# A change to a kernel

A Trainium2 kernel in Tile. Each change is traced through the code before it is run; then its result is given, and at the end why.

## The inputs

From the reference program:

~~~python
D_MODEL = 1024
BATCH = 1
SEQ = 1024
DEPTH = 1
LRU_HEADS = 16
LRU_HEAD_DIM = 64
D_LRU = LRU_HEADS * LRU_HEAD_DIM
SC_GROUPS = 8
SC_GROUP_DIM = 64
D_SC = SC_GROUPS * SC_GROUP_DIM
D_MIX = D_LRU + D_SC
D_IN = 2 * D_LRU + 3 * D_SC
LRU_CONV_WIDTH = 4
SC_CONV_WIDTH = 3
RG_C = 8.0
D_FF = 3 * D_MODEL
FFN_CONV_WIDTH = 3
EPS = 1e-6
MLA_HEADS = 4
QK_NOPE_DIM = 128
QK_ROPE_DIM = 64
QK_DIM = QK_NOPE_DIM + QK_ROPE_DIM
V_HEAD_DIM = 128
Q_LORA_RANK = 512
KV_LORA_RANK = 256
MLA_WIDTH = MLA_HEADS * V_HEAD_DIM
ROPE_THETA = 10000.0
Q_BLOCK = 128
POOL_WINDOWS = (2, 4, 8, 16)
POOL_GROUPS = len(POOL_WINDOWS)
POOL_WIDTH = D_MODEL - MLA_WIDTH
POOL_GROUP_DIM = POOL_WIDTH // POOL_GROUPS
MIX_WIDTH = MLA_WIDTH + POOL_WIDTH
IN_SPLITS = (Q_LORA_RANK, KV_LORA_RANK, QK_ROPE_DIM, MLA_WIDTH, POOL_WIDTH, POOL_WIDTH)
IN_WIDTH = sum(IN_SPLITS)
RMS_EPS = 1e-6
LN_EPS = 1e-5
_drawn_inputs = setup_inputs
def setup_inputs(seed=0):
    out = dict(first_inputs(seed))
    for name, value in second_inputs(seed + 1).items():
        if name != "x":
            out[name + "_2"] = value
    return out
def setup_inputs(seed=0):
    import zlib
    import numpy as np
    out = dict(_drawn_inputs(seed))
    spreads = {}
    factors = {'norm1_g': 3.446,
     'lru_ba': 8.0,
     'lru_bx': 8.0,
     'norm2_g': 5.073,
     'final_g': 2.819,
     'q_norm_g_2': 8.0,
     'kv_norm_g_2': 8.0,
     'pool_scale_2': 3.38,
     'ln_b_2': 2.869}
    for name, (base, spread) in spreads.items():
        noise = np.random.default_rng([zlib.crc32(name.encode()), seed]).standard_normal(out[name].shape)
        drawn = base * np.exp(spread * noise) if base else spread * noise
        out[name] = __import__('jax').numpy.asarray(drawn.astype(out[name].dtype))
    for name, factor in factors.items():
        out[name] = (out[name] * factor).astype(out[name].dtype)
    return out
~~~

## The kernel

This version passes the check below. Parts that the changes do not touch are left out, as marked.

~~~python
import math
from contextlib import ExitStack
import numpy as np
import concourse.bass as bass
import concourse.tile as tile
from concourse import mybir
from concourse._compat import with_exitstack
F32 = mybir.dt.float32
F32R = mybir.dt.float32r
BF16 = mybir.dt.bfloat16
I32 = mybir.dt.int32
AF = mybir.ActivationFunctionType
ALU = mybir.AluOpType
ADD, SUB, MUL, MAX = ALU.add, ALU.subtract, ALU.mult, ALU.max
PSUM = bass.MemoryType.PSUM
DRAM = bass.MemoryType.DRAM
P = 128
S = 1024
D = 1024
NT = 8
NU = 35
LEAD = 3
WARM = 18
RMS_EPS = 1e-6
LN_EPS = 1e-5
RG_C = 8.0
ALPHA = 2.0 ** 0.25
QK_SCALE = 192.0 ** -0.5
N_CST = 160
def shape_constants():
    c = np.zeros((P, N_CST), np.float32)
    c[:, 0:P] = np.eye(P, dtype=np.float32)
    f = (np.float64(10000.0) ** (-(np.arange(32) / 32))).astype(np.float32)
    c[:, P] = np.tile(f, 4)
    c[:, 130:146] = 1.0 / np.arange(1, 17, dtype=np.float32)
    return c
def turn_parts(e):
    x = (2.0 ** e / (2 * math.pi)) % 1.0
    parts = []
    for s in (12, 24, 36):
        q = round(x * 2.0 ** s) / 2.0 ** s
        parts.append(q)
        x -= q
    return parts
@with_exitstack
def kernel_body(ctx: ExitStack, tc: tile.TileContext, I, out):
    nc = tc.nc
    V, A, G, PE, SY = nc.vector, nc.scalar, nc.gpsimd, nc.tensor, nc.sync
    up = ctx.enter_context(tc.tile_pool(name="up", bufs=1))
    cp = ctx.enter_context(tc.tile_pool(name="cp", bufs=1))
    pp = ctx.enter_context(tc.tile_pool(name="pp", bufs=1, space=PSUM))
    dp = ctx.enter_context(tc.tile_pool(name="dp", bufs=1, space=DRAM))
    count = [0]
    def U(nm, dt=F32, shape=(P, 1024)):
        count[0] += 1
        return up.tile(list(shape), dt, name=f"{nm}_{count[0]}", tag="U", bufs=NU)
    def HT(nm, dt=F32R):
        count[0] += 1
        return up.tile([P, 8, 512], dt, name=f"{nm}_{count[0]}", tag="H", bufs=4)
    def PS(nm):
        count[0] += 1
        return pp.tile([P, 1024], F32, name=f"{nm}_{count[0]}", tag="ps", bufs=4)
    def small(nm, w, bufs=1, dt=F32):
        count[0] += 1
        return cp.tile([P, w], dt, name=f"{nm}_{count[0]}", tag=nm, bufs=bufs)
    def f(ap):
        return ap.bitcast(F32)
    def split(src, nm, shape=(P, 1024), E=V):
        hi = U(nm + "h", F32R, shape)
        lo = U(nm + "l", F32R, shape)
        A.copy(hi, src)
        E.tensor_tensor(lo, src, f(hi), SUB)
        return hi, lo
    def products(ps, terms, first=True, last=True):
        n = len(terms)
        for j, (l, r) in enumerate(terms):
            PE.matmul(ps, lhsT=l, rhs=r, start=(first and j == 0), stop=(last and j == n - 1))
    def three(l, r, li, ri):
        return [(l[0][li], r[0][ri]), (l[0][li], r[1][ri]), (l[1][li], r[0][ri])]
    cst = cp.tile([P, N_CST], F32, name="cst")
    ident = cst[:, 0:P]
    freq = cst[:, P:P + 1]
    ones = cp.tile([P, P], F32, name="ones")
    ones_r = cp.tile([P, P], F32R, name="ones_r")
    eps = cp.tile([P, 4], F32, name="eps")
    vec = cp.tile([P, 96], F32, name="vec")
    fvec = cp.tile([P, 144], F32, name="fvec")
    sp8 = cp.tile([P, 8], F32, name="sp8")
    nsp8 = cp.tile([P, 8], F32, name="nsp8")
    X = []
    for t in range(NT):
        X.append(U(f"x{t}"))
    def g_bcast(ap, nm):
        t = U(nm)
        SY.dma_start(t, ap.partition_broadcast(P))
        return t
# ... lines 97 to 104 left out
    def vec_load():
        r_lru = I["lru_conv_w"][0].rearrange("j (c p) -> (j c) p", p=P)
        SY.dma_start(rows[0:32, 0, :], r_lru)
        for j, nm in enumerate(("lru_conv_b", "lru_ba", "lru_bx", "lru_lambda")):
            dst, src = rows[32 + 8 * j:40 + 8 * j, 0, :], I[nm][0].rearrange("(c p) -> c p", p=P)
            if nm == "lru_bx":
                SY.dma_start(dst[:, 0:64], src[:, 64:128])
                SY.dma_start(dst[:, 64:128], src[:, 0:64])
            else:
                SY.dma_start(dst, src)
        SY.dma_start(rows[64:76, 0, :], I["sc_conv_w"][0].rearrange("j (c p) -> (j c) p", p=P))
        SY.dma_start(rows[76:80, 0, :], I["q_norm_g_2"].rearrange("(c p) -> c p", p=P))
# ... lines 117 to 121 left out
    def vec_setup():
        ps = PS("vecps")
# ... lines 124 to 131 left out
        V.tensor_scalar(t[0], lam, -1.0, None, MUL)
        V.tensor_tensor(t[1], lam, t[0], MAX)
        A.activation(t[2], t[1], AF.Exp, scale=-1.0)
        V.tensor_scalar(t[1], t[2], 2.0, None, ADD)
# ... lines 136 to 142 left out
        V.tensor_scalar(t[4], t[4], 2.0, None, MUL)
        V.scalar_tensor_tensor(t[4], t[0], 0.0, t[4], MAX, ADD)
        V.tensor_scalar(sp8, t[4], RG_C, None, MUL)
        V.tensor_scalar(nsp8, t[4], -RG_C, None, MUL)
    def lw(j, c):
        k = j * 8 + c
        return vec[:, k:k + 1]
    def vcol(k):
        return vec[:, k:k + 1]
    def fw(j, fi):
        k = j * 48 + fi
        return fvec[:, k:k + 1]
    due = {}
    step = [0]
    def post(delay, fn, front=False):
        due.setdefault(step[0] + delay, []).append(fn)
        if front:
            fronts.append(fn)
    soon, fronts = [], []
    def post_soon(fn):
        if soon:
            soon[-1].insert(0, fn)
        else:
            post(1, fn)
    class Chunk:
        def __init__(self, load, cut, body):
            self.load, self.cut, self.body = load, cut, body
    def w_cols(ap, c0, nm):
        st = {}
        def load():
            st["raw"] = U(nm, F32, (P, 8, P))
            SY.dma_start(st["raw"], ap[:, c0:c0 + P].rearrange("(k p) c -> p k c", p=P))
        def cut():
            st["w"] = split(st.pop("raw"), nm, (P, 8, P))
        return st, load, cut
    def w_rows(ap, r0s, nm):
        st = {}
        def load():
            st["raw"] = []
            for r0 in r0s:
                t = U(nm)
                SY.dma_start(t, ap[r0:r0 + P, :])
                st["raw"].append(t)
        def cut():
            st["w"] = [split(t, nm) for t in st.pop("raw")]
        return st, load, cut
    H = [[None, None], [None, None]]
    def mm_cols(ps, w, n, k0=0, k1=8, c0=0, c1=512):
        terms = []
        for k in range(k0, k1):
            terms += three(w, (H[0][n], H[1][n]), (slice(None), k, slice(None)), (slice(None), k, slice(c0, c1)))
        products(ps[:, n * 512 + c0:n * 512 + c1], terms, k0 == 0, k1 == 8)
    def col_chunk(ap, c0, nm, after, load=None):
        st, ld, cut = w_cols(ap, c0, nm)
        if load is not None:
            ld = lambda: load(st)
        def body(items):
            for it in items:
                it()
            ps = PS(nm)
            mm_cols(ps, st["w"], 0)
            mm_cols(ps, st["w"], 1)
            after(ps)
        ch = Chunk(ld, cut, body)
        ch.st, ch.after, ch.nm = st, after, nm
        return ch
    def mm_rows(ps, y, w, t, halves=(0, 1)):
        terms = [[], []]
        for n in halves:
            li = (slice(None), slice(t * P, (t + 1) * P))
            ri = (slice(None), slice(n * 512, (n + 1) * 512))
            for e in range(len(y)):
                terms[n] += three(y[e], w[e], li, ri)
            products(ps[:, n * 512:(n + 1) * 512], terms[n])
    def add_x(t, ps):
        V.tensor_tensor(X[t], X[t], ps, ADD)
    def row_chunk(ap, r0s, nm, get_y, take):
        st, ld, cut = w_rows(ap, r0s, nm)
        def body(items):
            y = get_y()
            todo = sorted(items, key=lambda it: it not in fronts)
            soon.append(todo)
            for t in range(NT):
                ps = PS(nm)
                mm_rows(ps, y, st["w"], t)
# ... lines 228 to 234 left out
        ch.st, ch.get_y, ch.nm = st, get_y, nm
        return ch
    def rsqrt_col(v, out, tmp):
        A.activation(tmp[:, 0:1], v, AF.Sqrt)
        newton(v, out, tmp)
    def newton(v, out, tmp):
        V.reciprocal(out, tmp[:, 0:1])
        V.tensor_tensor(tmp[:, 1:2], out, v, MUL)
        V.scalar_tensor_tensor(tmp[:, 1:2], tmp[:, 1:2], -0.5, out, MUL, MUL)
        V.scalar_tensor_tensor(out, tmp[:, 1:2], 1.5, out, ADD, MUL)
    class Norm:
        def __init__(self, gB, inplace):
            self.gB, self.inplace, self.st = gB, inplace, {}
            for a in range(2):
                for n in range(2):
                    H[a][n] = HT(f"H{a}{n}")
        def a(self, t):
            xn = U("xn")
            ss = small("ss", 4, 4)
            self.st[t] = (xn, ss)
            A.activation(xn, X[t], AF.Square, accum_out=ss[:, 0:1])
            root = A.activation(ss[:, 1:2], ss[:, 0:1], AF.Sqrt, scale=1.0 / D, bias=eps[:, 0:1])
            V.reciprocal(ss[:, 2:3], ss[:, 1:2])
            return root
        def b(self, t):
            self.b1(t, G)
            self.b2(t)
        def b1(self, t, N):
            ss = self.st[t][1]
            inv, tmp, v = ss[:, 2:3], ss[:, 3:4], ss[:, 0:1]
            N.tensor_scalar(v, v, 1.0 / D, RMS_EPS, MUL, ADD)
            N.tensor_tensor(tmp, inv, v, MUL)
            N.tensor_tensor(tmp, tmp, inv, MUL)
            N.tensor_scalar(tmp, tmp, -0.5, 1.5, MUL, ADD)
            N.tensor_tensor(inv, tmp, inv, MUL)
        def b2(self, t):
            xn, ss = self.st[t]
            dst = X[t] if self.inplace else xn
            V.scalar_tensor_tensor(dst, X[t], ss[:, 2:3], self.gB, MUL, MUL)
            self.st[t] = dst
        def T(self, t):
            self.T1(t)
            self.T2(t)
        def T1(self, t):
            src = self.st[t]
            ps = self.st[t] = PS("T")
            for k in range(8):
                PE.transpose(ps[:, k * P:(k + 1) * P], src[:, k * P:(k + 1) * P], ident)
        def T2(self, t):
            v = self.st.pop(t).rearrange("p (k t) -> p k t", k=8)
            sl = (slice(None), slice(None), slice((t % 4) * P, (t % 4 + 1) * P))
            A.copy(H[0][t // 4][sl], v)
            V.tensor_tensor(H[1][t // 4][sl], v, f(H[0][t // 4][sl]), SUB)
    def transition(tile_t, norm, first, second):
        for t in range(NT):
            tile_t(t)
            norm.a(t)
# ... lines 292 to 308 left out
    def joined(row, gname, inplace, first, second):
        g = {}
        def load():
            row.load()
            first.load()
            second.load()
            g["B"] = g_bcast(gname, "gB")
        def cut():
            row.cut()
            first.cut()
            second.cut()
        def body(items):
            todo = list(items)
            for it in todo:
                it()
            y = row.get_y()
            def tile_t(t):
                ps = PS(row.nm)
                mm_rows(ps, y, row.st["w"], t)
                add_x(t, ps)
            transition(tile_t, Norm(g["B"], inplace), first, second)
# ... lines 330 to 332 left out
    Y = {}
    xc_t, ge_t, gwt = {}, {}, {}
    LOW, HIGH = slice(0, 64), slice(64, 128)
    def gate_weights_load():
        t = gwt["raw"] = U("gates", F32, (P, 8, P))
        for nm, cols in (("lru_wa", (LOW, HIGH)), ("lru_wx", (HIGH, LOW))):
            w = I[nm][0].rearrange("(c two) i j -> two i c j", two=2)
            for rows_, half, col in zip((LOW, HIGH), (0, 1), cols):
                SY.dma_start(t[rows_, :, col], w[half])
    def stacked(src, rows_, nm, shape, twice):
        other = HIGH if rows_ == LOW else LOW
        hi = U(nm + "h", F32R, shape)
        lo = U(nm + "l", F32R, shape) if twice else hi
        A.copy(hi[rows_], src[rows_])
        V.tensor_tensor(lo[other], src[rows_], f(hi[rows_]), SUB)
        if not twice:
            return hi
        A.copy(hi[other], src[rows_])
        V.tensor_tensor(lo[rows_], src[rows_], f(hi[rows_]), SUB)
        return hi, lo
    def gate_weights_cut():
        t = gwt.pop("raw")
        gwt["w"] = [stacked(t, r, "gates", (P, 8, P), True) for r in (LOW, HIGH)]
    def lru_conv(c, ps):
        xc = U("xc")
        A.activation(xc, ps, AF.Identity, bias=vcol(32 + c), scale=lw(3, c))
        for j in range(1, 4):
            V.scalar_tensor_tensor(xc[:, j:], ps[:, :S - j], lw(3 - j, c), xc[:, j:], MUL, ADD)
        xc_t[c] = xc, [stacked(xc, r, "xc", (P, 1024), False) for r in (LOW, HIGH)]
    def lru_gates(c):
        xc, xs = xc_t[c]
        pa, pb = PS("pa"), PS("pb")
        for ps, w, x in zip((pa, pb), gwt["w"], xs):
            for n in range(2):
                ns = slice(n * 512, (n + 1) * 512)
                products(ps[:, ns], [(part[:, c, :], x[:, ns]) for part in w])
        xc_t[c] = xc
        post_soon(lambda: lru_1(c, pa, pb))
    def lru_1(c, pa, pb):
        r, i = U("r"), U("i")
        A.activation(r[LOW], pa[LOW], AF.Sigmoid, bias=vcol(40 + c)[LOW])
        A.activation(i[LOW], pa[HIGH], AF.Sigmoid, bias=vcol(48 + c)[HIGH])
        A.activation(r[HIGH], pb[HIGH], AF.Sigmoid, bias=vcol(40 + c)[HIGH])
        A.activation(i[HIGH], pb[LOW], AF.Sigmoid, bias=vcol(48 + c)[LOW])
        a, b = U("a"), U("b")
        A.activation(b, r, AF.Tanh, scale=sp8[:, c:c + 1])
# ... lines 379 to 383 left out
    def lru_2(c, a, b, i):
        A.activation(b, b, AF.Sqrt)
        V.tensor_tensor(b, b, i, MUL)
        V.tensor_tensor_scan(i, a, b, 0.0, MUL, ADD)
        G.tensor_tensor(i, i, ge_t.pop(c), MUL)
        Y[c] = split(i, f"y{c}")
    def x_chunk(c):
        def after(ps):
            post(1, lambda: lru_conv(c, ps), True)
            post(3, lambda: lru_gates(c))
        return col_chunk(w_in, c * P, f"wx{c}", after)
    def g_chunk(c):
        def gelu(ps):
            ge = U("ge")
            A.activation(ge, ps, AF.Gelu_apprx_tanh)
            ge_t[c] = ge
        return col_chunk(w_in, 1024 + c * P, f"wg{c}", lambda ps: post(1, lambda: gelu(ps)))
    sc_t = {}
    def sc_c_chunk(c):
        def ev(ps):
            t = U("scc")
            A.copy(t, ps)
            sc_t[c] = t
        return col_chunk(w_in, 2560 + c * P, f"wc{c}", lambda ps: post(1, lambda: ev(ps)))
    def sc_x_chunk(c):
        def ev(ps):
            v = sc_t[c]
            V.tensor_tensor(v, v, ps, MUL)
            o = U("sco")
            A.activation(o, v, AF.Copy, scale=vcol(64 + 2 * 4 + c))
            for j in range(1, 3):
                V.scalar_tensor_tensor(o[:, j:], v[:, :S - j], vcol(64 + (2 - j) * 4 + c), o[:, j:], MUL, ADD)
            sc_t[c] = o
        return col_chunk(w_in, 3072 + c * P, f"ws{c}", lambda ps: post(1, lambda: ev(ps)))
    def sc_b_chunk(c):
        def ev(ps):
            o = sc_t.pop(c)
            V.tensor_tensor(o, o, ps, MUL)
            Y[8 + c] = split(o, f"y{8 + c}")
        return col_chunk(w_in, 2048 + c * P, f"wb{c}", lambda ps: post(1, lambda: ev(ps)))
    def o_chunk(j):
        return row_chunk(w_out, [2 * j * P, (2 * j + 1) * P], f"wo{j}",
                         lambda: [Y.pop(2 * j), Y.pop(2 * j + 1)], add_x)
    w_up = I["w_up"][0]
    w_down = I["w_down"][0]
    NF = 24
    ff_t, GY = {}, {}
    def ff_chunk(fi, up_half):
        base = NF if up_half else 0
        def conv(ps):
            o = U("ffc")
            A.activation(o, ps, AF.Copy, scale=fw(2, base + fi))
            for j in range(1, 3):
                V.scalar_tensor_tensor(o[:, j:], ps[:, :S - j], fw(2 - j, base + fi), o[:, j:], MUL, ADD)
            if not up_half:
                A.activation(o, o, AF.Gelu_apprx_tanh)
                ff_t[fi] = o
            else:
                g = ff_t.pop(fi)
                V.tensor_tensor(o, o, g, MUL)
                GY[fi] = split(o, f"gy{fi}")
        return col_chunk(w_up, (base + fi) * P, f"wf{base + fi}", lambda ps: post(1, lambda: conv(ps)))
    def d_chunk(j):
        return row_chunk(w_down, [2 * j * P, (2 * j + 1) * P], f"wd{j}",
                         lambda: [GY.pop(2 * j), GY.pop(2 * j + 1)], add_x)
# ... lines 449 to 451 left out
    def start_load():
        def x_load(t):
            SY.dma_start(X[t], I["x"][0, t * P:(t + 1) * P, :])
# ... lines 455 to 460 left out
        g0.load()
        for t in range(4, NT):
            x_load(t)
        vec_load()
        gate_weights_load()
    def start_body(items):
        with tc.manual_schedule():
            warm = PS("warm")
            for _ in range(WARM):
                PE.matmul(warm[:, 0:P], lhsT=ones, rhs=ones, start=True, stop=True)
            norm = Norm(start_t["g"], False)
            pa, pb = PS(x0.nm), PS(g0.nm)
            for t in range(2):
# ... lines 474 to 523 left out
    chunks.append(Chunk(start_load, lambda: None, start_body))
    order = "X1 G1 C0 X2 X3 G3 G2 S0 X4 G4 B0 O0 C1 X5 G5 S1 X6 G6 B1 O1 X7 G7 C2 O2 S2 B2 O3 O4 C3 S3 B3"
    kinds = {"X": x_chunk, "G": g_chunk, "C": sc_c_chunk, "S": sc_x_chunk, "B": sc_b_chunk, "O": o_chunk}
    for w in order.split():
        chunks.append(kinds[w[0]](int(w[1:])))
    chunks.append(joined(o_chunk(5), I["norm2_g"][0, :], False, ff_chunk(0, False), ff_chunk(0, True)))
    for fi in range(1, NF):
        chunks.append(ff_chunk(fi, False))
        chunks.append(ff_chunk(fi, True))
        if fi >= 2 and fi % 2 == 0 and fi < NF - 2:
            chunks.append(d_chunk(fi // 2 - 1))
    chunks.append(d_chunk(NF // 2 - 2))
# ... lines 536 to 539 left out
    R_d = [dp.tile([P, D], F32, name=f"R{t}") for t in range(NT)]
    def pool_weights():
        t = U("pw", F32, (P, 4, P))
        SY.dma_start(t, I["pool_w_2"].rearrange("g c d -> c g d"))
        post(2, lambda: pw_t.update(w=split(t, "pw", (P, 4, P))))
    def u_chunk(g):
        def ev(ps):
            u, s = U("u"), U("us")
            A.copy(u, ps)
            src, w = u, 1
            o = s
            for lvl in range(g + 1):
                A.copy(o[:, 0:w], src[:, 0:w])
                V.tensor_tensor(o[:, w:], src[:, w:], src[:, :S - w], ADD)
                w *= 2
                if lvl < g:
                    src, o = o, (U("us2") if lvl == 0 else src)
                    if o is u:
                        raise AssertionError
            V.tensor_tensor(o[:, 0:w], o[:, 0:w], cst[:, 130:130 + w], MUL)
            V.tensor_scalar(o[:, w:], o[:, w:], 1.0 / w, None, MUL)
            V.tensor_tensor(o, o, u, SUB)
            PL[g] = split(o, "pool")
        return col_chunk(w_in2, 1344 + g * P, f"wu{g}", lambda ps: post(1, lambda: ev(ps)))
    def gb_chunk(g):
        def ev(ps):
            t = U("sgb")
            A.activation(t, ps, AF.Silu)
            pl_t[g] = t
        def mix():
            ps = PS("pm")
            cx = (slice(None), g, slice(None))
            pl = PL.pop(g)
            for n in range(2):
                ri = (slice(None), slice(n * 512, (n + 1) * 512))
                products(ps[:, n * 512:(n + 1) * 512], three(pw_t["w"], pl, cx, ri))
            post(1, lambda: fin(ps))
        def fin(ps):
            t = pl_t.pop(g)
            V.scalar_tensor_tensor(t, ps, vcol(82 + g), t, MUL, MUL)
            YB[g] = split(t, f"yb{g}")
        def after(ps):
            post(1, lambda: ev(ps))
            post(2, mix)
        return col_chunk(w_in2, 1856 + g * P, f"wgb{g}", after)
    def ob_chunk(j):
        def take(t, ps):
            if j == 0:
                V.scalar_tensor_tensor(X[t], X[t], ALPHA, ps, MUL, ADD)
            else:
                add_x(t, ps)
                G.dma_start(R_d[t], X[t])
                if t == NT - 1:
                    X.clear()
        return row_chunk(w_out2, [512 + 2 * j * P, 512 + (2 * j + 1) * P], f"wob{j}",
                         lambda: [YB.pop(2 * j), YB.pop(2 * j + 1)], take)
    rot = {}
    def angles():
        pos = I["positions_2"]
        pi = U("posi", I32, (P, 256))
        for q in range(4):
            SY.dma_start(pi[32 * q:32 * q + 32, :], pos[0, q * 256:(q + 1) * 256].partition_broadcast(32))
        w = U("angw", F32, (P, 4, 256))
        w2 = U("angw2", F32, (P, 4, 256))
        post(1, lambda: angles_2(pi, w, w2))
    def angles_2(pi, w, w2):
        ang, c, n, acc = (w[:, j, :] for j in range(4))
        q1, q2, fin, _ = (w2[:, j, :] for j in range(4))
        MAGIC = 1.5 * 2.0 ** 23
        V.tensor_copy(ang, pi)
        V.tensor_scalar(ang, ang, freq, None, MUL)
        first = True
        for e in (19, 7, -5):
            m = MAGIC * 2.0 ** e
# ... lines 614 to 616 left out
            V.tensor_scalar(n, c, 2.0 ** -e, None, MUL)
            ka, kb, kc = turn_parts(e)
            V.tensor_scalar(q1, n, ka, None, MUL)
            V.tensor_scalar(q2, q1, MAGIC, None, ADD)
            V.tensor_scalar(q2, q2, MAGIC, None, SUB)
            V.tensor_tensor(q1, q1, q2, SUB)
            V.scalar_tensor_tensor(q1, n, kb, q1, MUL, ADD)
            V.scalar_tensor_tensor(q1, n, kc, q1, MUL, ADD)
            if first:
                V.tensor_copy(acc, q1)
            else:
                V.tensor_tensor(acc, acc, q1, ADD)
            first = False
        V.scalar_tensor_tensor(acc, ang, 1.0 / (2 * math.pi), acc, MUL, ADD)
        V.tensor_scalar(q2, acc, MAGIC, None, ADD)
# ... lines 632 to 637 left out
        TP = 2 * math.pi * (1 - 2.0 ** -22)
# ... lines 639 to 641 left out
        cd = dp.tile([32, S], F32, name="cos_d")
        sd = dp.tile([32, S], F32, name="sin_d")
        nd = dp.tile([32, S], F32, name="nsin_d")
        for q in range(4):
            sl = slice(32 * q, 32 * q + 32)
            G.dma_start(cd[:, q * 256:(q + 1) * 256], c[sl, :])
            G.dma_start(sd[:, q * 256:(q + 1) * 256], q1[sl, :])
            G.dma_start(nd[:, q * 256:(q + 1) * 256], fin[sl, :])
        def reload():
            C, Sg = U("cosT"), U("sinT")
            for b in range(4):
                SY.dma_start(C[32 * b:32 * b + 32, :], cd)
                SY.dma_start(Sg[32 * b:32 * b + 32, :], nd if b % 2 == 0 else sd)
            rot["C"], rot["S"] = C, Sg
        post(1, reload)
    def rotate(ps, nm):
        a, b = U(nm + "a"), U(nm + "b")
        A.copy(a, ps)
        for r in range(4):
            o = r ^ 1
            G.dma_start(b[32 * r:32 * r + 32, :], a[32 * o:32 * o + 32, :])
        return a, b
    def rotate_2(a, b):
        V.tensor_tensor(a, a, rot["C"], MUL)
        V.tensor_tensor(b, b, rot["S"], MUL)
        V.tensor_tensor(a, a, b, ADD)
        return a
    LQ, LKV, KR, GA = {}, {}, {}, {}
    GA_d = [dp.tile([P, S], F32, name=f"GA{h}") for h in range(4)]
    def low_chunk(store, j, c0, nm, last):
        def ev(ps):
            t = U(nm)
            A.copy(t, ps)
            store[j] = t
            if last is not None:
                last()
        return col_chunk(w_in2, c0, f"{nm}{j}", lambda ps: post(1, lambda: ev(ps)))
    def low_norm(store, n, gk, width, nm):
        acc = U("lsq")
        A.activation(acc, store[0], AF.Square)
        for j in range(1, n):
            sq = U("lsq")
            A.activation(sq, store[j], AF.Square)
            V.tensor_tensor(acc, acc, sq, ADD)
        parts = split(acc, nm)
        def sums():
            ps = PS("lss")
            for h in range(2):
                hs = slice(h * 512, (h + 1) * 512)
                products(ps[:, hs], [(ones_r, x[:, hs]) for x in parts])
            post(1, lambda: fin(ps))
        def fin(ps):
            v, s, y = acc, U("lsd"), U("linv")
            V.tensor_scalar(v, ps, 1.0 / width, RMS_EPS, MUL, ADD)
            A.activation(s, v, AF.Ln, scale=2.0 ** -40)
            A.activation(y, s, AF.Exp, scale=-0.5, bias=eps[:, 3:4])
            V.tensor_tensor(s, y, v, MUL)
            V.scalar_tensor_tensor(s, s, -0.5, y, MUL, MUL)
            V.scalar_tensor_tensor(y, s, 1.5, y, ADD, MUL)
            for j in range(n):
                t = store[j]
                V.scalar_tensor_tensor(t, t, vcol(gk + j), y, MUL, MUL)
                store[j] = split(t, nm)
        post(1, sums)
    def kr_chunk():
        def load(st):
            raw = U("wkr", F32, (P, 8, P))
            src = w_in2[:, 768:832].rearrange("(k p) c -> p k c", p=P)
            SY.dma_start(raw[:, :, 0:64], src)
            SY.dma_start(raw[:, :, 64:128], src)
            st["raw"] = raw
        def ev(ps):
            a, b = rotate(ps, "kr")
            def fin():
                KR["w"] = split(rotate_2(a, b), "kk")
            post(1, fin)
        return col_chunk(w_in2, 768, "wkr", lambda ps: post(1, lambda: ev(ps)), load=load)
    def ga_chunk(h):
        def ev(ps):
            t = U(f"ga{h}")
            A.activation(t, ps, AF.Silu)
            G.dma_start(GA_d[h], t)
        return col_chunk(w_in2, 832 + h * P, f"wga{h}", lambda ps: post(1, lambda: ev(ps)))
    hooks = {}
    hooks[id(chunks[-8])] = [angles]
    chunks.append(joined(last_d, I["final_g"], True, u_chunk(0), gb_chunk(0)))
    hooks[id(chunks[-1])] = [pool_weights]
    def xq_chunk(j):
        return low_chunk(LQ, j, j * P, "xq", (lambda: low_norm(LQ, 4, 76, 512.0, "lq")) if j == 3 else None)
    def xkv_chunk(j):
        return low_chunk(LKV, j, 512 + j * P, "xkv",
                         (lambda: low_norm(LKV, 2, 80, 256.0, "lkv")) if j == 1 else None)
    QN, QT, KN, WQ, VV = {}, {}, {}, {}, []
    w_uq = I["w_uq_2"].rearrange("(k p) c -> p k c", p=P)
    w_ukv = I["w_ukv_2"]
    def q_rope_chunk(p):
        st = {}
        def load():
            raw = U("wqr", F32, (P, 4, P))
            for j in range(2):
                c0 = (2 * p + j) * 192 + 128
                SY.dma_start(raw[:, :, 64 * j:64 * j + 64], w_uq[:, :, c0:c0 + 64])
            st["raw"] = raw
        def cut():
            st["w"] = split(st.pop("raw"), "wqr", (P, 4, P))
        def body(items):
            for it in items:
                it()
            ps = PS("qr")
            for n in range(2):
                terms = []
                for k in range(4):
                    terms += three(st["w"], LQ[k], (slice(None), k), (slice(None), slice(n * 512, (n + 1) * 512)))
                products(ps[:, n * 512:(n + 1) * 512], terms)
            a, b = rotate(ps, "qr")
            post(1, lambda: q_rope_fin(a, b, p))
        return Chunk(load, cut, body)
    def q_rope_fin(a, b, p):
        hi, lo = split(rotate_2(a, b), "qr")
        G.dma_start(b[0:64, :], f(hi)[64:128, :])
        G.dma_start(f(hi)[64:128, :], f(lo)[0:64, :])
        G.dma_start(f(lo)[0:64, :], b[0:64, :])
        QT[2 * p], QT[2 * p + 1] = hi, lo
    def q_nope_chunk(p):
        st = {}
        def load():
            raw = U("wqn", F32, (P, 2, 4, P))
            for j in range(2):
                h = 2 * p + j
                SY.dma_start(raw[:, j], w_uq[:, :, h * 192:h * 192 + 128])
            st["raw"] = raw
        def cut():
            st["w"] = split(st.pop("raw"), "wqn", (P, 2, 4, P))
        def body(items):
            for it in items:
                it()
            for j in range(2):
                ps = PS("qn")
                for n in range(2):
                    terms = []
                    for k in range(4):
                        terms += three(st["w"], LQ[k], (slice(None), j, k), (slice(None), slice(n * 512, (n + 1) * 512)))
                    products(ps[:, n * 512:(n + 1) * 512], terms)
                QN[2 * p + j] = split(ps, "qn")
            if p == 1:
                LQ.clear()
        return Chunk(load, cut, body)
    def kv_chunk():
        st = {}
        def load():
            st["raw"] = []
            for k in range(2):
                t = U("wkv")
                SY.dma_start(t, w_ukv[k * P:(k + 1) * P, :])
                st["raw"].append(t)
        def cut():
            st["w"] = [split(t, "wkv") for t in st.pop("raw")]
        def body(items):
            for it in items:
                it()
            w = st["w"]
            def kn(h):
                ps = PS("kn")
                for n in range(2):
                    terms = []
                    for k in range(2):
                        terms += three(w[k], LKV[k], (slice(None), slice(h * 256, h * 256 + 128)),
                                       (slice(None), slice(n * 512, (n + 1) * 512)))
                    products(ps[:, n * 512:(n + 1) * 512], terms)
                KN[h] = split(ps, "kn")
            VV.extend([HT("Vh"), HT("Vl")])
            for t2 in range(4):
                if t2 == 3:
                    kn(0)
                ps = PS("v")
                for j in range(2):
                    t = 2 * t2 + j
                    terms = []
                    for k in range(2):
                        wv = [x.rearrange("p (h two d) -> p h two d", h=4, two=2)[:, :, 1, :] for x in w[k]]
                        li = (slice(None), slice(t * P, (t + 1) * P))
                        terms += three(LKV[k], wv, li, (slice(None),) * 3)
                    products(ps[:, j * 512:(j + 1) * 512], terms)
                v = ps.rearrange("p (t c) -> p t c", t=2)
                sl = (slice(None), slice(2 * t2, 2 * t2 + 2), slice(None))
                A.copy(VV[0][sl], v)
                V.tensor_tensor(VV[1][sl], v, f(VV[0][sl]), SUB)
            attention(kn)
        return Chunk(load, cut, body)
    kinds = {"U": u_chunk, "G": gb_chunk, "O": ob_chunk, "Q": xq_chunk, "K": xkv_chunk, "R": lambda j: kr_chunk(),
             "A": ga_chunk, "r": q_rope_chunk, "n": q_nope_chunk, "V": lambda j: kv_chunk()}
    for w in "U1 G1 U2 G2 U3 O0 G3 K0 K1 R0 Q0 Q1 Q2 Q3 O1 A0 A1 r0 n0 r1 n1 A2 A3 V0".split():
        chunks.append(kinds[w[0]](int(w[1:])))
        if w == "A2":
            hooks[id(chunks[-1])] = [lambda: masks_make()]
    masks = []
    def masks_make():
        pos = I["positions_2"]
        hk, lk = U("hk"), U("lk")
        pk = U("pk", I32)
        SY.dma_start(pk, pos[0, :].partition_broadcast(P))
        qm = U("qm", I32, (P, 16))
        pq, qi = qm[:, 0:8], qm[:, 8:16]
        SY.dma_start(pq, pos[0, :].rearrange("(i p) -> p i", p=P))
        qf = U("qf", F32, (P, 16))
        hq, lq = qf[:, 0:8], qf[:, 8:16]
        ki = U("ki", I32)
        V.tensor_scalar(ki, pk, 12, None, ALU.arith_shift_right)
        V.tensor_scalar(hk, ki, 4096.0, None, MUL)
        V.tensor_scalar(ki, pk, 4095, None, ALU.bitwise_and)
        V.tensor_copy(lk, ki)
        V.tensor_scalar(qi, pq, 12, None, ALU.arith_shift_right)
        V.tensor_scalar(hq, qi, -4096.0, None, MUL)
        V.tensor_scalar(qi, pq, 4095, None, ALU.bitwise_and)
        V.tensor_copy(lq, qi)
        def make(i):
            m = U("mtmp")
            if i % 2 == 0:
                masks.append(U("mask", BF16, (P, 2, S)))
            G.tensor_scalar(m, hk, 1.0, hq[:, i:i + 1], MUL, ADD)
            V.scalar_tensor_tensor(m, lk, lq[:, i:i + 1], m, SUB, ADD)
            V.tensor_scalar(masks[i // 2][:, i % 2, :], m, 0.0, -1e30, ALU.is_gt, MUL)
        for i in range(NT):
            post(i // 3, lambda i=i: make(i))
    def attention(kn):
        N = 32
        sm_t, pt_t, ya, wo, Rt = {}, {}, {}, {}, {}
        def scores(n):
            h, i = divmod(n, 8)
            ps = PS("s")
            qs = (slice(None), slice(i * P, (i + 1) * P))
            for b in range(2):
                ks = (slice(None), slice(b * 512, (b + 1) * 512))
                terms = three(QN[h], KN[h], qs, ks)
                terms.append((QT[h][qs], KR["w"][0][ks]))
                terms.append((QT[h][qs], KR["w"][1][ks]))
                products(ps[:, b * 512:(b + 1) * 512], terms)
            s = U("sc")
            st = small("st", 4, 4)
            V.tensor_tensor_reduce(s, ps, masks[i // 2][:, i % 2, :], 1.0, -3.0e38, ADD, MAX, st[:, 0:1])
            V.tensor_scalar(st[:, 1:2], st[:, 0:1], -QK_SCALE, None, MUL)
            A.activation(s, s, AF.Exp, scale=QK_SCALE, bias=st[:, 1:2], accum_out=st[:, 2:3])
            sm_t[n] = s, st
        def weights(n):
            s, st = sm_t[n]
            V.reciprocal(st[:, 3:4], st[:, 2:3])
            A.activation(s, s, AF.Copy, scale=st[:, 3:4])
        def turn(n):
            s, _ = sm_t.pop(n)
            if n % 2 == 0:
                pt_t[n // 2] = HT("PT")
            pt = pt_t[n // 2]
            ps = PS("t")
            for k in range(8):
                PE.transpose(ps[:, k * P:(k + 1) * P], s[:, k * P:(k + 1) * P], ident)
            v = ps.rearrange("p (k q) -> p k q", k=8)
            hi = pt[:, :, (n % 2) * P:(n % 2 + 1) * P]
            lo = pt[:, :, 256 + (n % 2) * P:256 + (n % 2 + 1) * P]
            A.copy(hi, v)
            V.tensor_tensor(lo, v, f(hi), SUB)
        def values(j):
            h, q = divmod(j, 4)
            pt = pt_t.pop(j)
            ps = PS("o")
            terms = []
            for k in range(8):
                li = (slice(None), k, slice(h * P, (h + 1) * P))
                vh, vl = VV[0][li], VV[1][li]
                ph, pl = pt[:, k, 0:256], pt[:, k, 256:512]
                terms += [(vh, ph), (vh, pl), (vl, ph)]
            products(ps[:, 0:256], terms)
            qs = slice(q * 256, (q + 1) * 256)
            g = GA[h][:, qs]
            if q == 0:
                ya[h] = U("yah", F32R), U("yal", F32R)
            V.tensor_tensor(g, g, ps[:, 0:256], MUL)
            A.copy(ya[h][0][:, qs], g)
            V.tensor_tensor(ya[h][1][:, qs], g, f(ya[h][0][:, qs]), SUB)
        def gate_load(h):
            GA[h] = U("ga")
            SY.dma_start(GA[h], GA_d[h])
        gate_load(0)
        for n in range(N + 3):
            if n % 8 == 5 and n // 8 < 3:
                gate_load(n // 8 + 1)
            if n < N:
                scores(n)
                if n % 8 == 1 and n // 8 >= 1:
                    h = n // 8
                    for e in ([0, 1] if h == 1 else [h]):
                        t = U("wo2")
                        SY.dma_start(t, w_out2[e * P:(e + 1) * P, :])
                        wo[e] = t
                if n % 8 == 4 and n // 8 >= 1:
                    h = n // 8
                    for e in ([0, 1] if h == 1 else [h]):
                        wo[e] = split(wo[e], "wo2")
            if n < 3:
                kn(n + 1)
            if 2 <= n < N + 2:
                turn(n - 2)
            if n >= 4 and n % 2 == 0:
                values((n - 4) // 2)
            if n < N:
                weights(n)
            if N - 4 <= n < N:
                t = n - (N - 4)
                Rt[t] = U("rt")
                SY.dma_start(Rt[t], R_d[t])
            if n == N - 2:
                gB, bB = g_bcast(I["ln_g_2"][0, :], "lng"), g_bcast(I["ln_b_2"][0, :], "lnb")
            if n >= N:
                last_product(n - N, ya, wo, Rt, gB, bB)
        for t in range(3, NT):
            last_product(t, ya, wo, Rt, gB, bB)
    def last_product(t, ya, wo, Rt, gB, bB):
        if t + 2 < NT and t + 2 not in Rt:
            Rt[t + 2] = U("rt")
            SY.dma_start(Rt[t + 2], R_d[t + 2])
        r = Rt[t]
        last = t >= NT - 2
        y, w = [ya[h] for h in range(4)], [wo[h] for h in range(4)]
        if t == NT - 1:
            ps = [PS("o2"), PS("o2")]
            for n in range(2):
                mm_rows(ps[n], y, w, t, (n,))
        else:
            ps = [PS("o2")] * 2
            mm_rows(ps[0], y, w, t)
        bs = small("bs", 12, 2)
        st = small("lst", 8, 2)
        halves = [slice(0, 512), slice(512, 1024)]
        for h, hs in enumerate(halves):
            V.tensor_tensor(r[:, hs], r[:, hs], ps[h][:, hs], ADD)
            V.bn_stats(bs[:, 6 * h:6 * h + 6], r[:, hs])
        V.bn_aggr(st[:, 0:2], bs)
        v, inv, tmp, nb = st[:, 2:3], st[:, 3:4], st[:, 4:6], st[:, 6:7]
        V.tensor_scalar(v, st[:, 1:2], LN_EPS, None, ADD)
        if not last:
            rsqrt_col(v, inv, tmp)
            V.scalar_tensor_tensor(nb, st[:, 0:1], -1.0, inv, MUL, MUL)
            A.activation(r, r, AF.Identity, bias=nb, scale=inv)
            G.tensor_tensor(r, r, gB, MUL)
            G.tensor_tensor(r, r, bB, ADD)
            SY.dma_start(out[0, t * P:(t + 1) * P, :], r)
        else:
            A.activation(tmp[:, 0:1], v, AF.Sqrt)
            V.scalar_tensor_tensor(r[:, halves[0]], r[:, halves[0]], st[:, 0:1], gB[:, halves[0]], SUB, MUL)
            newton(v, inv, tmp)
            V.scalar_tensor_tensor(r[:, halves[1]], r[:, halves[1]], st[:, 0:1], gB[:, halves[1]], SUB, MUL)
            for hs in halves:
                if t == NT - 1:
                    V.scalar_tensor_tensor(r[:, hs], r[:, hs], inv, bB[:, hs], MUL, ADD)
                else:
                    A.activation(r[:, hs], r[:, hs], AF.Copy, scale=inv)
                    G.tensor_tensor(r[:, hs], r[:, hs], bB[:, hs], ADD)
                SY.dma_start(out[0, t * P:(t + 1) * P, hs], r[:, hs])
    n = len(chunks)
    for s in range(min(LEAD, n)):
        chunks[s].load()
    chunks[0].cut()
    for s in range(n):
# ... lines 1004 to 1014 left out
    for s in range(n, n + 8):
        step[0] = s
        for it in due.pop(s, []):
            it()
_INS = ['x', 'norm1_g', 'w_in', 'lru_conv_w', 'lru_conv_b', 'lru_wa', 'lru_ba', 'lru_wx', 'lru_bx',
        'lru_lambda', 'sc_conv_w', 'w_out', 'norm2_g', 'w_up', 'ffn_conv_w', 'w_down', 'final_g',
        'positions_2', 'w_in_2', 'q_norm_g_2', 'w_uq_2', 'kv_norm_g_2', 'w_ukv_2', 'pool_w_2',
        'pool_scale_2', 'w_out_2', 'ln_g_2', 'ln_b_2']
_OUT = ((1, 1024, 1024), 'float32')
def kernel(**inputs):
    import concourse.bacc as _bacc
    from concourse.bass_utils import run_bass_kernel_spmd as _run
    nc = _bacc.Bacc("TRN2", target_bir_lowering=False, num_devices=1)
    arrays, aps = {}, {}
    for name in _INS + ["cst"]:
        a = shape_constants() if name == "cst" else np.ascontiguousarray(inputs[name])
        arrays[f"in_{name}_dram"] = a
        aps[name] = nc.dram_tensor(f"in_{name}_dram", a.shape, mybir.dt.from_np(a.dtype), kind="ExternalInput").ap()
    o = nc.dram_tensor("out_0_dram", _OUT[0], mybir.dt.from_np(np.dtype(_OUT[1])), kind="ExternalOutput").ap()
    with tile.TileContext(nc) as tc:
        kernel_body(tc, aps, o)
    r = _run(nc, [arrays], core_ids=[0])
    return r.results[0]["out_0_dram"]
~~~

## The check

Each version is built for the chip and then run in the instruction-level simulator with its race detector on. The run must end, and the outputs must be finite and agree with the reference within bounds. A version can fail by a data race, a semaphore race, a deadlock, NaN or inf, wrong values, a read of memory that it has not written, or a refusal by the build. The simulator fills memory that was never written with NaN and refuses most reads of bytes that still belong to an earlier tile. Tile gives a tile its slot at its first write; tiles of one tag take their slots in the order in which the code first writes them, while other ready work may be reordered; a deadlock over slots is found when the kernel is built.

## Change 1, to the kernel above

~~~diff
--- before.py
+++ after.py
@@ -731,6 +731,8 @@
     def xkv_chunk(j):
         return low_chunk(LKV, j, 512 + j * P, "xkv",
                          (lambda: low_norm(LKV, 2, 80, 256.0, "lkv")) if j == 1 else None)
+    QN_d, KN_d = ([[dp.tile([P, S], F32, name=f"{nm}{h}_{j}") for j in range(2)] for h in range(4)] for nm in ("QN", "KN"))
+    QT_d = [dp.tile([P, S], F32, name=f"QT{h}") for h in range(4)]
     QN, QT, KN, WQ, VV = {}, {}, {}, {}, []
     w_uq = I["w_uq_2"].rearrange("(k p) c -> p k c", p=P)
     w_ukv = I["w_ukv_2"]
@@ -758,10 +760,9 @@
         return Chunk(load, cut, body)
     def q_rope_fin(a, b, p):
         hi, lo = split(rotate_2(a, b), "qr")
-        G.dma_start(b[0:64, :], f(hi)[64:128, :])
-        G.dma_start(f(hi)[64:128, :], f(lo)[0:64, :])
-        G.dma_start(f(lo)[0:64, :], b[0:64, :])
-        QT[2 * p], QT[2 * p + 1] = hi, lo
+        for j, rows_ in enumerate((LOW, HIGH)):
+            SY.dma_start(QT_d[2 * p + j][LOW], f(hi)[rows_])
+            SY.dma_start(QT_d[2 * p + j][HIGH], f(lo)[rows_])
     def q_nope_chunk(p):
         st = {}
         def load():
@@ -782,7 +783,7 @@
                     for k in range(4):
                         terms += three(st["w"], LQ[k], (slice(None), j, k), (slice(None), slice(n * 512, (n + 1) * 512)))
                     products(ps[:, n * 512:(n + 1) * 512], terms)
-                QN[2 * p + j] = split(ps, "qn")
+                spill(QN_d[2 * p + j], split(ps, "qn"))
             if p == 1:
                 LQ.clear()
         return Chunk(load, cut, body)
@@ -808,11 +809,10 @@
                         terms += three(w[k], LKV[k], (slice(None), slice(h * 256, h * 256 + 128)),
                                        (slice(None), slice(n * 512, (n + 1) * 512)))
                     products(ps[:, n * 512:(n + 1) * 512], terms)
-                KN[h] = split(ps, "kn")
+                spill(KN_d[h], split(ps, "kn"))
             VV.extend([HT("Vh"), HT("Vl")])
             for t2 in range(4):
-                if t2 == 3:
-                    kn(0)
+                kn(t2)
                 ps = PS("v")
                 for j in range(2):
                     t = 2 * t2 + j
@@ -826,7 +826,11 @@
                 sl = (slice(None), slice(2 * t2, 2 * t2 + 2), slice(None))
                 A.copy(VV[0][sl], v)
                 V.tensor_tensor(VV[1][sl], v, f(VV[0][sl]), SUB)
-            attention(kn)
+            rv = nc.values_load(in_order, min_val=0, max_val=1, skip_runtime_bounds_check_because="it is the result of a comparison")
+            with tc.If(rv != 0) as ordered:
+                attention(True)
+            with ordered.Else():
+                attention(False)
         return Chunk(load, cut, body)
     kinds = {"U": u_chunk, "G": gb_chunk, "O": ob_chunk, "Q": xq_chunk, "K": xkv_chunk, "R": lambda j: kr_chunk(),
              "A": ga_chunk, "r": q_rope_chunk, "n": q_nope_chunk, "V": lambda j: kv_chunk()}
@@ -834,7 +838,11 @@
         chunks.append(kinds[w[0]](int(w[1:])))
         if w == "A2":
             hooks[id(chunks[-1])] = [lambda: masks_make()]
+    def spill(dst, parts):
+        for d, t in zip(dst, parts):
+            SY.dma_start(d, f(t))
     masks = []
+    in_order = cp.tile([1, 1], I32, name="in_order")
     def masks_make():
         pos = I["positions_2"]
         hk, lk = U("hk"), U("lk")
@@ -845,6 +853,16 @@
         SY.dma_start(pq, pos[0, :].rearrange("(i p) -> p i", p=P))
         qf = U("qf", F32, (P, 16))
         hq, lq = qf[:, 0:8], qf[:, 8:16]
+        rounded = U("order")[0:1, :]
+        ends = cp.tile([1, 12], F32, name="ends")
+        most, least, below = ends[:, 0:4], ends[:, 4:8], ends[:, 8:12]
+        V.tensor_copy(rounded, pk[0:1, :])
+        blocks = rounded.rearrange("p (b k) -> p b k", b=4)
+        V.tensor_reduce(most, blocks, mybir.AxisListType.X, MAX)
+        V.tensor_reduce(least, blocks, mybir.AxisListType.X, ALU.min)
+        V.tensor_tensor(below[:, 0:3], most[:, 0:3], least[:, 1:4], ALU.is_lt)
+        V.tensor_reduce(below[:, 3:4], below[:, 0:3], mybir.AxisListType.X, ALU.min)
+        V.tensor_copy(in_order, below[:, 3:4])
         ki = U("ki", I32)
         V.tensor_scalar(ki, pk, 12, None, ALU.arith_shift_right)
         V.tensor_scalar(hk, ki, 4096.0, None, MUL)
@@ -863,22 +881,25 @@
             V.tensor_scalar(masks[i // 2][:, i % 2, :], m, 0.0, -1e30, ALU.is_gt, MUL)
         for i in range(NT):
             post(i // 3, lambda i=i: make(i))
-    def attention(kn):
+    def attention(causal):
         N = 32
+        def seen(i):
+            return 2 * (i // 2 + 1) if causal else NT
         sm_t, pt_t, ya, wo, Rt = {}, {}, {}, {}, {}
         def scores(n):
             h, i = divmod(n, 8)
             ps = PS("s")
             qs = (slice(None), slice(i * P, (i + 1) * P))
-            for b in range(2):
-                ks = (slice(None), slice(b * 512, (b + 1) * 512))
+            w = seen(i) * P
+            for b in range((w + 511) // 512):
+                ks = (slice(None), slice(b * 512, min(w, (b + 1) * 512)))
                 terms = three(QN[h], KN[h], qs, ks)
                 terms.append((QT[h][qs], KR["w"][0][ks]))
                 terms.append((QT[h][qs], KR["w"][1][ks]))
-                products(ps[:, b * 512:(b + 1) * 512], terms)
-            s = U("sc")
+                products(ps[ks], terms)
+            s = U("sc")[:, 0:w]
             st = small("st", 4, 4)
-            V.tensor_tensor_reduce(s, ps, masks[i // 2][:, i % 2, :], 1.0, -3.0e38, ADD, MAX, st[:, 0:1])
+            V.tensor_tensor_reduce(s, ps[:, 0:w], masks[i // 2][:, i % 2, 0:w], 1.0, -3.0e38, ADD, MAX, st[:, 0:1])
             V.tensor_scalar(st[:, 1:2], st[:, 0:1], -QK_SCALE, None, MUL)
             A.activation(s, s, AF.Exp, scale=QK_SCALE, bias=st[:, 1:2], accum_out=st[:, 2:3])
             sm_t[n] = s, st
@@ -892,11 +913,12 @@
                 pt_t[n // 2] = HT("PT")
             pt = pt_t[n // 2]
             ps = PS("t")
-            for k in range(8):
+            kb = seen(n % 8)
+            for k in range(kb):
                 PE.transpose(ps[:, k * P:(k + 1) * P], s[:, k * P:(k + 1) * P], ident)
-            v = ps.rearrange("p (k q) -> p k q", k=8)
-            hi = pt[:, :, (n % 2) * P:(n % 2 + 1) * P]
-            lo = pt[:, :, 256 + (n % 2) * P:256 + (n % 2 + 1) * P]
+            v = ps.rearrange("p (k q) -> p k q", k=8)[:, 0:kb]
+            hi = pt[:, 0:kb, (n % 2) * P:(n % 2 + 1) * P]
+            lo = pt[:, 0:kb, 256 + (n % 2) * P:256 + (n % 2 + 1) * P]
             A.copy(hi, v)
             V.tensor_tensor(lo, v, f(hi), SUB)
         def values(j):
@@ -904,7 +926,7 @@
             pt = pt_t.pop(j)
             ps = PS("o")
             terms = []
-            for k in range(8):
+            for k in range(seen(2 * q)):
                 li = (slice(None), k, slice(h * P, (h + 1) * P))
                 vh, vl = VV[0][li], VV[1][li]
                 ph, pl = pt[:, k, 0:256], pt[:, k, 256:512]
@@ -920,8 +942,16 @@
         def gate_load(h):
             GA[h] = U("ga")
             SY.dma_start(GA[h], GA_d[h])
+        def head_load(h):
+            QN[h], KN[h], QT[h] = (U("qn", F32R), U("qn", F32R)), (U("kn", F32R), U("kn", F32R)), U("qt", F32R)
+            for t, src in ((KN[h][0], KN_d[h][0]), (QN[h][0], QN_d[h][0]), (KN[h][1], KN_d[h][1]),
+                           (QN[h][1], QN_d[h][1]), (QT[h], QT_d[h])):
+                SY.dma_start(f(t), src)
+        head_load(0)
         gate_load(0)
         for n in range(N + 3):
+            if n % 8 == 2 and n // 8 < 3:
+                head_load(n // 8 + 1)
             if n % 8 == 5 and n // 8 < 3:
                 gate_load(n // 8 + 1)
             if n < N:
@@ -936,16 +966,14 @@
                     h = n // 8
                     for e in ([0, 1] if h == 1 else [h]):
                         wo[e] = split(wo[e], "wo2")
-            if n < 3:
-                kn(n + 1)
             if 2 <= n < N + 2:
                 turn(n - 2)
             if n >= 4 and n % 2 == 0:
                 values((n - 4) // 2)
             if n < N:
                 weights(n)
-            if N - 4 <= n < N:
-                t = n - (N - 4)
+            if N - 2 <= n < N:
+                t = n - (N - 2)
                 Rt[t] = U("rt")
                 SY.dma_start(Rt[t], R_d[t])
             if n == N - 2:
~~~

### Trace

1. The diff in order.
 - Adds DRAM tiles `QN_d`, `KN_d` (4 heads × 2 parts) and `QT_d` (4), each [128, 1024] F32.
 - `q_rope_fin`: three in-place SBUF moves become four stores to `QT_d`.
 - `q_nope_chunk` and `kn`: the split pairs go to DRAM through `spill`; `kn(t2)` runs for all four heads before attention.
 - `kv_chunk`: `values_load` of `in_order`, then `attention(True)` under `tc.If` and `attention(False)` under `Else`.
 - `masks_make`: one U tile `order`, one cp tile `ends`, and five new Vector steps ending in `in_order`.
 - `scores`, `turn`, `values`: widths limited by `seen`.
 - `head_load`: five U tiles per head; `kn(n + 1)` removed; two early `Rt` loads instead of four.

2. Names. Are `spill` and `in_order` bound before use? They are assigned after `kv_chunk` is defined, but the bodies run in the final `for s in range(n)` loop, later than both. `LOW` and `HIGH` are set near `gwt`. `seen` is local to `attention`. All are bound.

3. DRAM tiles. Each has its own name, `QN0_0` to `KN3_1` and `QT0` to `QT3`, as `R{t}` and `GA{h}` have. No two names coincide. Element type is F32 on both sides of every DMA because `f(t)` is a bitcast; no cast is asked of the SY queue, which the Trainium skill's DMA page reserves for GpSimd.

4. Layout of `QT`. Old: `hi` ended as hi[0:64] over lo[0:64]; `lo` ended as hi[64:128] over lo[64:128]. New, j=0: `QT_d[2p][LOW]` = hi[0:64], `[HIGH]` = lo[0:64]. j=1: hi[64:128] and lo[64:128]. The stacked operands are identical, and `KR["w"]` still holds the key on both halves.

5. Who writes the DRAM bytes before `head_load`? `QN_d[2p+j]` is written in n0 and n1; `QT_d` by `q_rope_fin`, posted one step after r0 and r1; `KN_d[h]` by `kn(0..3)` at t2 = 0..3. The calls of `attention` in V0 come after all of these. One queue does not order a load behind the store that writes the bytes it reads, but these are pool tiles whose accesses Tile follows, so a load waits for its store's semaphore. `GA_d[3]` is stored by A3's posted item, which is in V0's items and runs at the top of the body.

6. The flag. `rounded` = `pk[0:1]` in fp32, viewed as 4 blocks of 256. `most` and `least` are [1,4]; `below[0:3]` = most[0:3] < least[1:4]; `below[3]` is their min; the copy makes 0 or 1 as I32. Columns 0:3 and then 3:4 are all written before they are read. Could rounding above 2^24 set it wrongly? Rounding is monotone, so a strict order after rounding implies a strict order before it. The operands are fp32 in SBUF on Vector, partition 0; legal. The result is within `min_val=0, max_val=1`.

7. Is the short range right? `seen(i)` = 2(i//2+1): i=0,1 give 2 blocks; i=4 gives 6; i=7 gives 8. With the flag set, keys of a later 256-block have positions above every query of this block, so each had mask -1e30 and weight 0. The query's own key stays within the range, so the maximum and the sum are unchanged.

8. Widths and written bits. i=0: w=256, one piece 0:256. i=4: w=768, pieces 0:512 and 512:768, each within one bank, each group starting its own bank. The reduction reads `ps[:, 0:w]` only. `turn` with kb=6 transposes columns 0:768 of an `s` that is 768 wide, and reads `[:, 0:6]`. Tiles n and n+1 of a pair share i//2, so `values(j)`, with k < `seen(2q)` = 2(q+1), reads exactly what both turns wrote, in hi columns 0:256 and lo columns 256:512. No unwritten byte is read. For `False` all are 8, as before.

9. Slots of tag U, 35. Trip n=2: masks 4, KR 2, heads 10, GA 1, scores 3; small. Trip n=18: masks 4, KR 2, heads 10, GA 2, scores 3, ya 4, wo 4, raw 1 = 30. Trip n=21: masks 4, KR 2, heads 10, GA 2, scores 3, ya 6, wo 6 = 33. Trip n=28: 4+2+5+1+3+6+6+raw 1+2 = 30, then ya 2 more with raw gone.

10. Last trips. At n=30, after `turn(28)`: masks 4, KR 2, head 5, GA 1, scores 2, ya 8, wo 8 = 30; Rt 1 and the two broadcasts make 33. At n=31: `s31` makes 34, `turn(29)` 33, Rt 34. At n=32 head 3 is gone: with masks and KR held for the other branch, about 29. At most 34 of 35, and each request waits only on earlier readers, so no cycle over U appears. Four early `Rt` tiles would have been tighter; the diff takes two.

11. Tag H, 4 slots: `Vh`, `Vl`, and two `PT`. At n=4 `turn(2)` opens pt 1 before `values(0)` frees pt 0: two live. The `Else` branch starts after the first branch's tiles have their releases. PSUM: `kn` and `v` take one tile each in turn of four. Before the branch, QN, KN and QT no longer stay resident, which lowers U demand and more than covers `order`.

12. Space. U 35 × 4096 = 143360, H 4 × 16384 = 65536, together 208896 of about 212,800 bytes: about 3,900 for cp. Printed cp with 32-byte rounding: 640+512+512+32+384+576+32+32 = 2720; the small tags 128+128+128+64 = 448; sum 3168. New: `ends` 64, `in_order` 32, total 3264. Lines 97 to 104 are not printed and might hold more; on the printed lines about 650 bytes remain.

13. Branch state. Is anything consumed by the first trace that the second needs? `sm_t, pt_t, ya, wo, Rt` are local; `QN`, `KN`, `QT`, `GA` are reassigned by `head_load` and `gate_load` in each trace; `KR`, `VV`, `masks`, `R_d` are read and not popped. The masks' `make` items have delays 0 to 2 from A2, the last falling at V0, before the branch. Each branch stores all of `out`, and one runs.

14. DMA-written F32R operands: `head_load` writes `f(t)`, and the matmul reads `t` as F32R. The values were rounded by `A.copy` into F32R or written as F32R by the subtraction, so a byte copy keeps them. `gate_weights_cut`, `rotate` and the partial bodies marked as left out are not decisive.

15. Weighing. No fault was met. The riskiest new access is the narrowed read in `values`, closed by `seen(2 * q)` matching `seen(n % 8)` for both turns of the pair; next come the 34-of-35 slots and the branch construct with `values_load`, whose exact build rules the Trainium skill does not say. The forecast is a pass, with the remainder on a build refusal or a slot cycle across the two branches.

Verdict before the run: it passes the check (chance of passing: 77 in 100).

### Result

The version passed the check. It also gave the right result on a Trainium2 chip.

## Why change 1 passed

A near version deadlocked:

~~~text
DeadlockException: Deadlock detected!
Tile sc_1152_10169 (needed by I-10171, InstCustomDveAnt from kernel.py::899) is waiting for a slot of tag 'U' of pool 'up' (bufs=35); all of that tag's slots are held by ga_1130_10065, kkh_1002_9107, kkl_1003_9108, knh_1127_10038, knh_1135_10091, knh_1141_10121, knh_1147_10151, knl_1128_10039, knl_1136_10092, knl_1142_10122, knl_1148_10152, lkvh_1000_9100, lkvh_998_9095, lkvl_1001_9101, lkvl_999_9096, mask_1102_9831, mask_1105_9840, mask_1113_9906, mask_1118_9967, qnh_1069_9655, qnh_1072_9684, qnh_1087_9769, qnh_1090_9798, qnl_1070_9656, qnl_1073_9685, qnl_1088_9770, qnl_1091_9799, qrh_1066_96 [cut]
[cut]
~~~

From that version to this one (the hunks that bear on the fault; 2 others are left out):

~~~diff
--- before.py
+++ after.py
@@ -732,4 +732,6 @@
         return low_chunk(LKV, j, 512 + j * P, "xkv",
                          (lambda: low_norm(LKV, 2, 80, 256.0, "lkv")) if j == 1 else None)
+    QN_d, KN_d = ([[dp.tile([P, S], F32, name=f"{nm}{h}_{j}") for j in range(2)] for h in range(4)] for nm in ("QN", "KN"))
+    QT_d = [dp.tile([P, S], F32, name=f"QT{h}") for h in range(4)]
     QN, QT, KN, WQ, VV = {}, {}, {}, {}, []
     w_uq = I["w_uq_2"].rearrange("(k p) c -> p k c", p=P)
@@ -759,8 +761,7 @@
     def q_rope_fin(a, b, p):
         hi, lo = split(rotate_2(a, b), "qr")
-        G.dma_start(b[0:64, :], f(hi)[64:128, :])
-        G.dma_start(f(hi)[64:128, :], f(lo)[0:64, :])
-        G.dma_start(f(lo)[0:64, :], b[0:64, :])
-        QT[2 * p], QT[2 * p + 1] = hi, lo
+        for j, rows_ in enumerate((LOW, HIGH)):
+            SY.dma_start(QT_d[2 * p + j][LOW], f(hi)[rows_])
+            SY.dma_start(QT_d[2 * p + j][HIGH], f(lo)[rows_])
     def q_nope_chunk(p):
         st = {}
@@ -783,5 +784,5 @@
                         terms += three(st["w"], LQ[k], (slice(None), j, k), (slice(None), slice(n * 512, (n + 1) * 512)))
                     products(ps[:, n * 512:(n + 1) * 512], terms)
-                QN[2 * p + j] = split(ps, "qn")
+                spill(QN_d[2 * p + j], split(ps, "qn"))
             if p == 1:
                 LQ.clear()
@@ -809,9 +810,8 @@
                                        (slice(None), slice(n * 512, (n + 1) * 512)))
                     products(ps[:, n * 512:(n + 1) * 512], terms)
-                KN[h] = split(ps, "kn")
+                spill(KN_d[h], split(ps, "kn"))
             VV.extend([HT("Vh"), HT("Vl")])
             for t2 in range(4):
-                if t2 == 3:
-                    kn(0)
+                kn(t2)
                 ps = PS("v")
                 for j in range(2):
@@ -829,7 +829,7 @@
             rv = nc.values_load(in_order, min_val=0, max_val=1, skip_runtime_bounds_check_because="it is the result of a comparison")
             with tc.If(rv != 0) as ordered:
-                attention(kn, True)
+                attention(True)
             with ordered.Else():
-                attention(kn, False)
+                attention(False)
         return Chunk(load, cut, body)
     kinds = {"U": u_chunk, "G": gb_chunk, "O": ob_chunk, "Q": xq_chunk, "K": xkv_chunk, "R": lambda j: kr_chunk(),
@@ -839,4 +839,7 @@
         if w == "A2":
             hooks[id(chunks[-1])] = [lambda: masks_make()]
+    def spill(dst, parts):
+        for d, t in zip(dst, parts):
+            SY.dma_start(d, f(t))
     masks = []
     in_order = cp.tile([1, 1], I32, name="in_order")
@@ -940,6 +943,14 @@
             GA[h] = U("ga")
             SY.dma_start(GA[h], GA_d[h])
+        def head_load(h):
+            QN[h], KN[h], QT[h] = (U("qn", F32R), U("qn", F32R)), (U("kn", F32R), U("kn", F32R)), U("qt", F32R)
+            for t, src in ((KN[h][0], KN_d[h][0]), (QN[h][0], QN_d[h][0]), (KN[h][1], KN_d[h][1]),
+                           (QN[h][1], QN_d[h][1]), (QT[h], QT_d[h])):
+                SY.dma_start(f(t), src)
+        head_load(0)
         gate_load(0)
         for n in range(N + 3):
+            if n % 8 == 2 and n // 8 < 3:
+                head_load(n // 8 + 1)
             if n % 8 == 5 and n // 8 < 3:
                 gate_load(n // 8 + 1)
@@ -956,6 +967,4 @@
                     for e in ([0, 1] if h == 1 else [h]):
                         wo[e] = split(wo[e], "wo2")
-            if n < 3:
-                kn(n + 1)
             if 2 <= n < N + 2:
                 turn(n - 2)
~~~

The easiest place to break is the supply of 35 `U` slots while both branches are traced. A tile that the `Else` trace still reads cannot be released during the first trace.

In the near version both calls of `attention` read `QN`, `QT` and, through `kn`, `LKV` and its weights. That makes 8 + 4 + 4 + 4 = 20 tiles, plus 4 masks and 2 `kk` = 26. `kn(0)` to `kn(3)` add 8 and `ga_1130` one: 35. By the code's naming order `sc_1152` is the score tile of n=3, and it found no slot. The message names 27 of these and is cut at `qrh_1066`; that the rest are the other `qr` tiles and the `wkv` splits is likely.

Here `spill(KN_d[h], split(ps, "kn"))`, its `QN` twin and the `QT_d` stores end those tiles before the branch. `kn(t2)` leaves no reader of `LKV` inside it. `head_load` gives each trace its own five tiles per head, so only masks and `kk`, 6 tiles, cross the branch. Recounted, demand is 20 at n=2, 33 at n=21 and 34 at n=31. The rule, a slot stays held at least until its last traced reader, comes from the code and the message.

The trace in hindsight. The forecast was right. Steps 9 to 11 decided it: the `U` counts recompute to 20, 30, 33, 30, 33 and 34, and step 11 names the drop in resident tiles that the near version lacked. It did not say that readers in the second trace are what would keep them resident.

One count in step 1 is false: it gives `masks_make` five new Vector steps, but the diff adds six (two `tensor_copy`, three `tensor_reduce`, one `tensor_tensor`). Nothing later rests on that count.

Step 5 on A3's item and step 13 on the mask items rest on the left-out final loop. Step 11's release before `Else`, and step 10's claim of no cycle, were guesses about the builder. The result settles that the slots, the space sum and the `values_load` branch build, and that the checked values agree in the simulator and on the chip.

To carry over. When a body is traced once per branch, count at least every tile that was written before the branches and is used in them or later as held through both traces, then add a trace's own peak and compare with the tag's slots.
